# A change to a kernel

A Trainium2 kernel in raw Bass. Each change is traced through the code before it is run; then its result is given, and at the end why.

## The inputs

From the reference program:

~~~python
D_MODEL = 1024
BATCH = 1
SEQ = 1024
DEPTH = 1
DEC_BATCH = 8
DEC_SEQ = 4
PAST_LEN = 1024
PAGE_SIZE = 128
HEAD_DIM = 64
NSA_HEADS = 8
NSA_GROUPS = 2
NSA_HPG = NSA_HEADS // NSA_GROUPS
RET_HEADS = 4
RET_DK = 64
RET_DV = 64
MEM_HEADS = 4
N_MEM = 256
CMP_BLK = 32
CMP_STRIDE = 16
CMP_HID = 256
SLC_BLK = 64
N_SEL = 16
WINDOW = 512
Q_BLK = 128
RET_CHUNK = 128
N_EXPERTS = 32
TOP_K = 4
D_FF = 1024
SWIGLU_LIMIT = 7.0
SWIGLU_ALPHA = 1.702
MOE_BLK = 128
EPS = 1e-6
NEG = -1e30
BIG = 1e9
ROPE_BASE = 10000.0
SLC_RATIO = SLC_BLK // CMP_STRIDE
CMP_OVL = CMP_BLK // CMP_STRIDE - 1
NSA_Q_COLS = NSA_HEADS * HEAD_DIM
NSA_KV_COLS = 2 * NSA_GROUPS * HEAD_DIM
NSA_GATE_COLS = 3 * NSA_HEADS
RET_QK_COLS = RET_HEADS * RET_DK
RET_V_COLS = RET_HEADS * RET_DV
MEM_Q_COLS = MEM_HEADS * HEAD_DIM
SPLIT_SIZES = (NSA_Q_COLS, NSA_KV_COLS, NSA_KV_COLS, NSA_KV_COLS, NSA_GATE_COLS,
               RET_QK_COLS, RET_QK_COLS, RET_V_COLS, RET_V_COLS, MEM_Q_COLS)
~~~

The reference program's inputs, by name, type and shape:

~~~text
x_prompt: float32 [1, 1024, 1024]
x_sample: float32 [8, 4, 1024]
mem_prompt: float32 [1, 256, 1024]
cache_cmp_kv: float32 [1, 80, 128, 2, 2, 64]
cache_slc_kv: float32 [1, 80, 128, 2, 2, 64]
cache_win_kv: float32 [1, 8, 512, 2, 2, 64]
state_ret: float32 [1, 8, 4, 64, 64]
cache_mem_kv: float32 [1, 8, 256, 2, 4, 64]
page_table: int32 [8, 8]
norm1_g: float32 [1, 1024]
w_in: float32 [1, 1024, 2584]
q_norm_g: float32 [1, 64]
k_norm_cmp_g: float32 [1, 64]
k_norm_slc_g: float32 [1, 64]
k_norm_win_g: float32 [1, 64]
cmp_pe_k: float32 [1, 32, 64]
cmp_w1_k: float32 [1, 2048, 256]
cmp_w2_k: float32 [1, 256, 64]
cmp_pe_v: float32 [1, 32, 64]
cmp_w1_v: float32 [1, 2048, 256]
cmp_w2_v: float32 [1, 256, 64]
ret_norm_g: float32 [1, 64]
mem_norm_g: float32 [1, 1024]
w_mem_kv: float32 [1, 1024, 512]
mem_q_norm_g: float32 [1, 64]
mem_k_norm_g: float32 [1, 64]
w_out: float32 [1, 1024, 1024]
norm2_g: float32 [1, 1024]
w_router: float32 [1, 1024, 32]
b_router: float32 [1, 32]
w_up: float32 [1, 32, 1024, 2048]
b_up: float32 [1, 32, 2048]
w_down: float32 [1, 32, 1024, 1024]
b_down: float32 [1, 32, 1024]
~~~

## The kernel

This version passes the check below. Parts that the changes do not touch are left out, as marked.

~~~python
import concourse.bass as bass
from concourse import mybir
from contextlib import ExitStack
ALU = mybir.AluOpType
ACT = mybir.ActivationFunctionType
AX = mybir.AxisListType
F32 = mybir.dt.float32
BF16 = mybir.dt.bfloat16
I32 = mybir.dt.int32
P = 128
D = 1024
KC = D // P
S = 1024
PT = S // P
DB, QS = 8, 4
SR = DB * QS
T = S + SR
NT = PT + 1
HD = 64
G, HPG = 2, 4
# ... lines 21 to 23 left out
CQ, CKC, CKS, CKW, CGT, CRQ, CRK, CRV, CRG, CMQ = 0, 512, 768, 1024, 1280, 1304, 1560, 1816, 2072, 2328
EPS = 1e-6
NEG = -1e30
NCMP = 63
# ... lines 28 to 31 left out
NE, TOPK, FF = 32, 4, 1024
ALPHA, LIMIT = 1.702, 7.0
CAP = 176
WIDTHS = tuple(max(min(CAP, 180 - 4 * r), 168 - 2 * r, P) for r in range(NE))
NWIDE = sum(w > P for w in WIDTHS)
OB = 128
OB_MAX = -(-(T - P) // OB)
NOB = max(min((T * TOPK - n) // OB, n * OB_MAX) for n in range(1, NE + 1))
NG = -(-CAP // 32)
PAD = 32 * NG
TROWS = -(-(T + PAD) // 256) * 256
def shape_tables():
# ... lines 44 to 63 left out
    dn = p[None, None, :] - p[:, None, None]
# ... lines 65 to 75 left out
    for pair in range(2):
# ... lines 77 to 82 left out
    dn = a[None, :] - a[:, None]
    ds = np.zeros((P, 4, SR))
# ... lines 85 to 98 left out
    tok, gc = (p // 32) * QS + rq, (p % 32) // QS
# ... lines 100 to 108 left out
    at, packed = {}, []
# ... lines 110 to 119 left out
    tok = np.full((P, NT), T, np.int32)
# ... lines 121 to 128 left out
def rows(t):
    return SR if t == PT else P
def bc(ap, n):
    return ap.unsqueeze(2).broadcast_to([ap.shape[0], ap.shape[1], n])
def phase_project(nc, k):
    i, o, at, C = k.i, k.o, k.at, k.C
# ... lines 135 to 139 left out
    with ExitStack() as ctx:
        sb = lambda n, s, d=F32: ctx.enter_context(nc.sbuf_tensor(n, s, d))
        ps = lambda n, s, d=F32: ctx.enter_context(nc.psum_tensor(n, s, d))
        sem = k.sem
# ... lines 144 to 254 left out
        def _(pe):
            ident = C[:, at["ident"]]
# ... lines 257 to 421 left out
        def _(dve):
            n_dc = [0]
            def link(ins):
                n_dc[0] += 1
                ins.then_inc(s_dc, 1)
                dve.wait_ge(s_dc, n_dc[0])
# ... lines 428 to 440 left out
            def norm(t):
# ... lines 442 to 470 left out
                src = zz[:R, CRQ:CRQ + 512].rearrange("p (h x) -> p h x", x=32)
# ... lines 472 to 483 left out
            def retention(t):
# ... lines 485 to 488 left out
                for pair in range(2):
                    ins = nc.vector.scalar_tensor_tensor(out=Rst[:, pair, :], in0=Rst[:, pair, :],
# ... lines 491 to 508 left out
def phase_compress(nc, k):
    i, o, at, C, B = k.i, k.o, k.at, k.C, k.B
# ... lines 511 to 514 left out
    with ExitStack() as ctx:
        sb = lambda n, s, d=F32: ctx.enter_context(nc.sbuf_tensor(n, s, d))
        ps = lambda n, s, d=F32: ctx.enter_context(nc.psum_tensor(n, s, d))
        sem = k.sem
# ... lines 519 to 555 left out
        def load_pages(eng, gi, pool):
            b0, nb = SRC[gi]
            for b in range(nb):
                for pg in range(PAGES):
# ... lines 560 to 563 left out
                    src = i["cache_cmp_kv"][0, bass.ds(page, 1)].rearrange("o (m r) k g d -> (o m) r (k g) d", r=2)
                    h = 64 * (pg % 2)
                    dst = x2[h:h + 64, b, pg // 2].rearrange("p a (r d) -> p r a d", r=2)
# ... lines 567 to 621 left out
        def _(pe):
            ident = C[:, at["ident"]]
# ... lines 624 to 688 left out
            def link(ins):
                n_dc[0] += 1
                ins.then_inc(s_dc, 1)
                dve.wait_ge(s_dc, n_dc[0])
# ... lines 693 to 719 left out
def phase_prompt(nc, k):
    i, o, at, C, B = k.i, k.o, k.at, k.C, k.B
    wide = lambda x: UNITS[x][1] >= 4 and UNITS[x][0] in ("L", "W")
    win = lambda qt: list(range(max(0, qt - 4), qt + 1))
    UNITS = []
# ... lines 725 to 750 left out
    NPT, LAG = 4, 2
# ... lines 752 to 756 left out
    with ExitStack() as ctx:
        sb = lambda n, s, d=F32: ctx.enter_context(nc.sbuf_tensor(n, s, d))
        ps = lambda n, s, d=F32: ctx.enter_context(nc.psum_tensor(n, s, d))
        sem = k.sem
# ... lines 761 to 772 left out
        s_sc, s_nm, s_ex, s_p = sem("scores_done"), sem("neg_max_ready"), sem("exp_done"), sem("p_scaled")
        s_t, s_te = sem("p_transposed"), sem("pT_evicted")
        s_pv, s_o = sem("value_step_done"), sem("attn_out_copied")
        s_dc, s_out, s_z = sem("prompt_dve_chain"), sem("ret_state_stored"), sem("zero_ready")
# ... lines 777 to 782 left out
        def _(sp):
            sp.dma_start(o["ret_p"].rearrange("l b (i a) d e -> (l b a d) i e", a=2), k.Rst[:]).then_inc(s_out, 16)
            sp.dma_start(k.slot_dram.rearrange("e (r s) w -> (e r) (s w)", r=4), i["empty_slots"].rearrange("e (r s) w -> (e r) (s w)", r=4)).then_inc(s_out, 16)
            sp.wait_ge(s_z, 1)
            for rows_dram in (k.acc_dram, k.h_dram):
                sp.dma_start(rows_dram[T:T + PAD, :].rearrange("(b p) d -> p b d", p=PAD // 2),
                             zero[:PAD // 2].unsqueeze(1).broadcast_to([PAD // 2, 2, D])).then_inc(s_out, 16)
            sp.wait_ge(s_out, 64)
        @block.gpsimd
        def _(pool):
            nc.gpsimd.memset(zero[:], 0.0).then_inc(s_z, 1)
        @block.tensor
        def _(pe):
            ident = C[:, at["ident"]]
            def scores(x):
# ... lines 798 to 814 left out
                else:
                    kT, first = (k.ksT, 0) if kind == "L" else (k.kwT, win(qt)[0])
# ... lines 817 to 827 left out
                    else:
# ... lines 829 to 833 left out
                        for gg in range(G):
# ... lines 835 to 837 left out
                            if gg == 0:
                                mm.then_inc(s_sc, 1)
                mm.then_inc(s_sc, 1)
# ... lines 841 to 860 left out
            def values(y):
# ... lines 862 to 864 left out
                src = PTs[y % NPT]
# ... lines 866 to 899 left out
        def _(act):
            def exponentials(x):
# ... lines 902 to 909 left out
                if kind == "M":
                    if qt:
                        act.wait_ge(s_t, last_step[("M", qt - 1, 0)] + 1)
                    for h in range(4):
                        c0 = 512 * (h % 2) + 256 * (h // 2)
                        ins = nc.scalar.activation(Pm[:, h, :], t[:, c0:c0 + 256], ACT.Exp, bias=nm[:, r, h:h + 1],
                                                   accum_out=den[:, r, h:h + 1])
                    ins.then_inc(s_ex, 1)
# ... lines 918 to 922 left out
                for g in range(G):
                    if wide(x) and g:
                        act.wait_ge(s_nm, ex_by[x])
                    src = sc[g][:, 0:w] if wide(x) else t[:, 512 * g:512 * g + w]
                    ins = nc.scalar.activation(pbuf(qt, c)[:, g, b:b + w], src, ACT.Exp, bias=nm[:, r, g:g + 1],
                                               accum_out=den[:, r, g:g + 1])
                    if wide(x) or g:
                        ins.then_inc(s_ex, 1)
            def evict(y):
# ... lines 932 to 938 left out
                nc.scalar.copy(PTs[y % NPT][:w, 0:n], ptp[y % 2][:w, 0:n]).then_inc(s_te, 1)
            nc.scalar.activation(k.gate[:, 0:PT, :], k.gate[:, 0:PT, :], ACT.Sigmoid).then_inc(s_sg, 1)
            nc.scalar.activation(k.gate[:SR, PT, :], k.gate[:SR, PT, :], ACT.Sigmoid).then_inc(s_sg, 1)
# ... lines 942 to 949 left out
        def _(dve):
            n_dc = [0]
            def link(ins):
                n_dc[0] += 1
                ins.then_inc(s_dc, 1)
                dve.wait_ge(s_dc, n_dc[0])
            def maxima(x):
                kind, qt, c = UNITS[x]
                t, r = sc[x % 2], x % 4
                dve.wait_ge(s_sc, ex_by[x] - wide(x))
# ... lines 960 to 962 left out
                if kind == "C":
# ... lines 964 to 967 left out
                    ins = nc.vector.tensor_tensor(Pc[:], s3, bc(cst[:, 0, :], NCMP), ALU.add)
                elif kind == "M":
                    ins = red(nm[:, r, :].rearrange("p (i a) -> p a i", a=2), t[:].rearrange("p (a i n) -> p a i n", a=2, i=2))
                elif not wide(x):
                    ins = red(nm[:, r, 0:2], t[:].rearrange("p (g n) -> p g n", g=G)[:, :, 0:width(kind, qt)])
                else:
                    red(nm[:, r, 0:1], sc[0][:, 0:width(kind, qt)]).then_inc(s_nm, 1)
                    dve.wait_ge(s_sc, ex_by[x])
                    ins = red(nm[:, r, 1:2], sc[1][:, 0:width(kind, qt)])
                ins.then_inc(s_nm, 1)
            def scale(x):
# ... lines 979 to 981 left out
                if kind == "C":
# ... lines 983 to 989 left out
                    ins = nc.vector.tensor_tensor(Pc[:], Pc[:], bc(cst[:, 2, :], NCMP), ALU.mult)
                elif kind == "M":
                    link(nc.vector.reciprocal(rs[:, r, :], den[:, r, :]))
                    ins = nc.vector.tensor_tensor(Pm[:], Pm[:], bc(rs[:, r, :], 256), ALU.mult)
                else:
                    link(nc.vector.reciprocal(rs[:, r, 0:G], den[:, r, 0:G]))
                    w, b = width(kind, qt), base(kind)
                    for g in range(G):
                        p = pbuf(qt, c)[:, g, b:b + w]
                        gt = (g * HPG + c) * 3 + (1 if kind == "L" else 2)
                        ins = nc.vector.tensor_scalar(p, p, rs[:, r, g:g + 1], k.gate[:, qt, gt:gt + 1], ALU.mult, ALU.mult)
                ins.then_inc(s_p, 1)
# ... lines 1002 to 1011 left out
            nc.vector.tensor_copy(identb[:], C[:, at["ident"]])
# ... lines 1013 to 1017 left out
            nc.vector.tensor_copy(cmpb[:], B[:, at["cmpmask"]].rearrange("p (t n) -> p t n", t=PT)).then_inc(s_m, 1)
            dve.wait_ge(s_sg, 2)
            copied = 0
            for x in range(len(AT)):
                first = x < len(UNITS) and not wide(x)
# ... lines 1023 to 1035 left out
def load_caches(eng, k, st, pool):
    for b in range(DB // 2):
        bb = DB // 2 * st + b
        for pg in range(PAGES):
# ... lines 1040 to 1043 left out
            src = k.i["cache_slc_kv"][0, bass.ds(page, 1)].rearrange("o t k g d -> (o t) (k g d)")
            eng.dma_start(k.nat[:, b, pg, :], src).then_inc((k.s_cache, k.s_cache_pool)[pool][st], 16)
# ... lines 1046 to 1057 left out
def phase_sample(nc, k):
    i, o, at, C, B = k.i, k.o, k.at, k.C, k.B
    NB = DB // 2
    SL, NS, WN, NW, CM = 0, 1024, 1056, 1568, 1600
    with ExitStack() as ctx:
        sb = lambda n, s, d=F32: ctx.enter_context(nc.sbuf_tensor(n, s, d))
        ps = lambda n, s, d=F32: ctx.enter_context(nc.psum_tensor(n, s, d))
        sem = k.sem
# ... lines 1066 to 1082 left out
        s_z, s_q = sem("queries_zeroed"), sem("queries_spread")
# ... lines 1084 to 1106 left out
        def _(pe):
            ident = C[:, at["ident"]]
            def turn(st, r):
                for j in range(NTR[st]):
# ... lines 1111 to 1114 left out
                    for m in range(4):
                        if st == 2:
                            src = nat_m[r][:, m % 2, (m // 2) * P:(m // 2 + 1) * P]
                        else:
                            src = nat[:, r, 4 * j + m, 0:P] if j < 2 else natw[:, r, m, 0:P]
                        mm = nc.tensor.transpose(tp[n % 3][:, m, :], src, ident)
                    mm.then_inc(s_t, 1)
            def score(st, r):
# ... lines 1123 to 1126 left out
                first, last = r == 0, r == len(rows_of[st]) - 1
# ... lines 1128 to 1140 left out
            for st in range(3):
# ... lines 1142 to 1167 left out
                if st < 2:
# ... lines 1169 to 1176 left out
                    nc.tensor.transpose(tp[0][:NCMP, 2, :], Pr[:, CM:], ident).then_inc(s_pt, 1)
# ... lines 1178 to 1204 left out
        def evict_keys(eng, copy, st, r, e):
            for j in range(NTR[st]):
# ... lines 1207 to 1212 left out
                copy(kT[r % 2][:, 512 * j:512 * j + 512], tp[n % 3][:].rearrange("p a b -> p (a b)")).then_inc(s_te[e], 1)
# ... lines 1214 to 1231 left out
        def _(pool):
            nc.gpsimd.memset(Qz[:], 0.0)
            nc.gpsimd.memset(Qf[:], 0.0)
            nc.gpsimd.memset(k.qT[:, :, 512:1024], 0.0).then_inc(s_z, 1)
# ... lines 1236 to 1238 left out
        def _(dve):
            n_dc = [0]
            def link(ins):
                n_dc[0] += 1
                ins.then_inc(s_dc, 1)
                dve.wait_ge(s_dc, n_dc[0])
            nc.vector.memset(imp[:], 0.0)
            nc.vector.memset(pen[:], 0.0)
            dve.wait_ge(s_z, 1)
            for st in range(2):
                for g in range(G):
                    h = slice(64 * g, 64 * g + 64)
                    src = k.qT[h, :, S + 16 * st:S + 16 * st + 16].rearrange("p c (b q) -> p b c q", q=QS)
# ... lines 1252 to 1263 left out
            for st in range(3):
# ... lines 1265 to 1318 left out
                else:
# ... lines 1320 to 1326 left out
                    for a in range(2):
                        h = slice(64 * a, 64 * a + 64)
                        for m in range(2):
                            src = ob[h, m * P:m * P + P].rearrange("p (b h q) -> p b h q", h=4, q=QS)[:, :, 2 * m + a, :]
                            nc.vector.tensor_copy(k.mixT[h, 6 + m, S:T].rearrange("p (b q) -> p b q", q=QS), src)
def phase_retention_out(nc, k):
    i, o, at, C, B = k.i, k.o, k.at, k.C, k.B
    with ExitStack() as ctx:
        sb = lambda n, s, d=F32: ctx.enter_context(nc.sbuf_tensor(n, s, d))
        ps = lambda n, s, d=F32: ctx.enter_context(nc.psum_tensor(n, s, d))
        sem = k.sem
# ... lines 1338 to 1347 left out
        s_l, s_z, s_q, s_s, s_m, s_o, s_d = (sem("state_loaded"), sem("qxi_zeroed"), sem("qxi_spread"), sem("s_ret_scores"),
# ... lines 1349 to 1355 left out
        def _(sp):
            for m in range(2):
                sp.dma_start(st[:, m], dram_state(i["state_ret"])[:, m]).then_inc(s_l, 16)
            sp.dma_start(gain, i["ret_norm_g"].broadcast_to([P, HD])).then_inc(s_l, 16)
# ... lines 1360 to 1365 left out
        def _(pool):
            nc.gpsimd.memset(qx[:], 0.0).then_inc(s_z, 1)
            load_caches(pool, k, 0, True)
        @block.tensor
        def _(pe):
# ... lines 1371 to 1389 left out
            mm.then_inc(s_d, 1)
# ... lines 1391 to 1396 left out
                    mm = nc.tensor.transpose(tp[t % 2][:, m, :R], k.oret[:R, t, m * P:m * P + P], C[:R, at["ident"]][:, :R])
                mm.then_inc(s_t, 1)
        @block.scalar
        def _(act):
# ... lines 1401 to 1404 left out
            nc.scalar.activation(ms[:SR, 4 * PT:], ms[:SR, 4 * PT:], ACT.Sqrt).then_inc(s_rt, 1)
            for t in range(NT):
                act.wait_ge(s_t, t + 1)
                nc.scalar.copy(k.mixT[:, 4:6, t * P:t * P + rows(t)], tp[t % 2][:, 0:2, :rows(t)]).then_inc(s_e, 1)
        @block.vector
        def _(dve):
            n_dc = [0]
            def link(ins):
                n_dc[0] += 1
                ins.then_inc(s_dc, 1)
                dve.wait_ge(s_dc, n_dc[0])
            dve.wait_ge(s_z, 1)
            for r in range(DB):
                nc.vector.tensor_copy(qx[:, :, r, r * QS:(r + 1) * QS], k.rT[:, 2:4, r * QS:(r + 1) * QS])
            for h in range(4):
                last = nc.vector.tensor_tensor(vz[:, h], k.rvs[:, h * 64:h * 64 + 64].unsqueeze(1).broadcast_to([SR, DB, HD]),
# ... lines 1421 to 1431 left out
            dve.wait_ge(s_d, 1)
            for m in range(2):
                f = st[:, m].rearrange("p b e -> p (b e)")
                last = nc.vector.scalar_tensor_tensor(out=f, in0=f, scalar=C[:, at["decay"]][:, 2 + m:3 + m], in1=dR[m][:],
# ... lines 1436 to 1448 left out
            for R, ts, a, b in parts:
# ... lines 1450 to 1452 left out
                last = nc.vector.tensor_tensor(k.oret[:R, ts], k.oret[:R, ts], sg[:R, ts], ALU.mult)
            last.then_inc(s_f, 1)
def phase_out(nc, k):
    i, at, C, B = k.i, k.at, k.C, k.B
    with ExitStack() as ctx:
        sb = lambda n, s, d=F32: ctx.enter_context(nc.sbuf_tensor(n, s, d))
        ps = lambda n, s, d=F32: ctx.enter_context(nc.psum_tensor(n, s, d))
        sem = k.sem
# ... lines 1461 to 1468 left out
        ss = sb("ss_e", [P, 4 * NT])
        e64, ebase, ones = sb("e64", [P, NE]), sb("expert_base", [P, NE]), sb("ones_r", [P, P])
        hot, t1 = sb("onehot", [P, 2, TOPK, NE]), sb("rt1", [P, NE])
# ... lines 1472 to 1480 stand in the diff
        op = [[ps(f"eo{j}{n}", [P, 512]) for n in range(2)] for j in range(2)]
        tp = [ps(f"etp{j}", [P, 4, P]) for j in range(2)]
        rp, rk = ps("erp", [P, NE]), ps("rankp", [P, NE])
# ... lines 1484 to 1488 left out
        s_m, s_rk, s_e, s_ge, s_d, s_sc = (sem("chosen_ready"), sem("ranks_done"), sem("gate_diff"), sem("gate_exp_done"),
# ... lines 1490 to 1494 left out
        xsrc = lambda t: i["x_prompt"][0, t * P:(t + 1) * P, :] if t < PT else i["x_sample"].rearrange("b s d -> (b s) d")
# ... lines 1496 to 1500 left out
        def _(sp):
            def load_x(t):
                if t >= 2:
                    sp.wait_ge(s_x2, t - 1)
                sp.dma_start(x[t % 2][:rows(t), :], xsrc(t)).then_inc(s_x[t % 2], 16)
            load_x(0)
            load_x(1)
            sp.dma_start(g2, i["norm2_g"].broadcast_to([P, D])).then_inc(s_g, 16)
            sp.dma_start(br, i["b_router"].broadcast_to([P, NE])).then_inc(s_g, 16)
# ... lines 1510 to 1513 left out
            for t in range(NT):
# ... lines 1515 to 1517 left out
                R = rows(t)
# ... lines 1519 to 1521 left out
            first = sp.value_load(k.order[0:1, 0:1], min_val=0, max_val=NE - 1)
            wu = i["w_up"][0].rearrange("e (k p) (h q n) -> e p k h q n", p=P, h=2, q=2)
            for g in range(2):
                sp.dma_start(k.early[:, g], wu[bass.ds(first, 1), :, :, g, 0, :].rearrange("o p k n -> (o p) k n")).then_inc(s_u, 16)
            sp.wait_ge(s_st[0], 32 * 5)
# ... lines 1527 to 1540 stand in the diff
                R = rows(t)
                pe.wait_ge(s_h, t + 1)
                for j in range(2):
                    if t >= 1:
# ... lines 1545 to 1547 left out
                    for m in range(4):
                        c = 4 * j + m
                        mm = nc.tensor.transpose(tp[j][:, m, :R], h[t % 2][:R, c * P:c * P + P], C[:R, at["ident"]][:, :R])
# ... lines 1551 to 1557 left out
            def ranks(t):
                R = rows(t)
                pe.wait_ge(s_m, t + 1)
                if t >= 1:
                    pe.wait_ge(s_d, t)
                nc.tensor.matmul(rk[:R, :], ones[:, :R], before_me[:, t, :], start=True, stop=False)
                nc.tensor.matmul(rk[:R, :], B[:, at["before"]][:, :R], M[:, t, :], start=False, stop=True).then_inc(s_rk, 1)
# ... lines 1565 to 1578 left out
                        mm = nc.tensor.transpose(tp[m // 4][:, m % 4, :], braw[:, m, :], C[:, at["ident"]])
# ... lines 1580 to 1595 left out
        def _(act):
            def evict(t):
                R = rows(t)
                for j in range(2):
# ... lines 1600 to 1602 left out
                    nc.scalar.copy(hT[:, 4 * j:4 * j + 4, :R], tp[j][:, :, :R]).then_inc(s_te, 1)
            def gates(t):
                R = rows(t)
                act.wait_ge(s_e, t + 1)
                nc.scalar.activation(gd[:R, t % 2, :], gd[:R, t % 2, :], ACT.Exp, accum_out=gs[:R, t % 2:t % 2 + 1]).then_inc(s_ge, 1)
# ... lines 1608 to 1624 left out
        def _(dve):
            V = nc.vector
            n_dc = [0]
            def link(ins):
                n_dc[0] += 1
                ins.then_inc(s_dc, 1)
                dve.wait_ge(s_dc, n_dc[0])
            def rows_out(t):
# ... lines 1633 to 1637 left out
                for n in range(2):
                    half = xx[:R].rearrange("p (b y c j) -> p y c b j", b=4, y=2, c=4)[:, n]
                    last = V.tensor_tensor(half, blocks(op[t % 2][n][:R, :]), blocks(x[t % 2][:R, n * 512:n * 512 + 512]), ALU.add)
# ... lines 1641 to 1650 left out
            def choose(t):
# ... lines 1652 to 1656 left out
                for j in range(TOPK):
# ... lines 1658 to 1663 left out
                V.tensor_scalar(gd[:R, t % 2, :], v, v[:, 0:1], None, ALU.subtract).then_inc(s_e, 1)
                link(V.tensor_reduce(M[:R, t, :], hot[:R, t % 2].rearrange("p j e -> p e j"), AX.X, ALU.add))
                V.tensor_tensor(before_me[:, t + 1, :], before_me[:, t, :], M[:, t, :], ALU.add).then_inc(s_m, 1)
            def destinations(t):
                R = rows(t)
                dve.wait_ge(s_rk, t + 1)
# ... lines 1670 to 1685 stand in the diff
            for t in range(NT):
                rows_out(t)
                if t == 0:
                    dve.wait_ge(s_bt, 1)
                    V.tensor_copy(k.buT[:], tp[0][:].rearrange("p a b -> p (a b)"))
                    V.tensor_copy(k.bdT[:], tp[1][:, 0:2, :].rearrange("p a b -> p (a b)")).then_inc(s_bc, 1)
                    dve.wait_ge(s_bc, 1)
                    lin = k.buT[:].rearrange("p (e c) -> p e c", e=NE)[:, :, 8:16]
                    V.tensor_scalar(lin, lin, 1.0, None, ALU.add)
                if t >= 1:
# ... lines 1696 to 1703 stand in the diff
            V.scalar_tensor_tensor(out=k.key[:], in0=op[1][0][:, 0:NE], scalar=float(NE), in1=ex, op0=ALU.mult, op1=ALU.subtract)
            link(V.scalar_tensor_tensor(out=mine[:, 0:1], in0=op[1][0][:NE, NE:NE + 1], scalar=float(NE), in1=C[:NE, at["part"]],
                                        op0=ALU.mult, op1=ALU.subtract))
# ... lines 1707 to 1711 left out
def phase_experts(nc, k):
    i, at, C = k.i, k.at, k.C
    with ExitStack() as ctx:
        sb = lambda n, s, d=F32: ctx.enter_context(nc.sbuf_tensor(n, s, d))
        ps = lambda n, s, d=F32: ctx.enter_context(nc.psum_tensor(n, s, d))
        sem = k.sem
# ... lines 1718 to 1731 stand in the diff
        obf, osf = sb("obf", [P, NOB]), sb("osf", [P, NOB])
        obe, obs = sb("overflow_experts", [P, NOB + 1], I32), sb("overflow_starts", [P, NOB], I32)
        up = [ps(f"up{j}", [P, 2, 256]) for j in range(2)]
# ... lines 1735 to 1743 stand in the diff
                                               sem("y_rows_scaled"), sem("rows_added"))
        s_carry, s_dc = sem("wait_carrier"), sem("experts_dve_chain")
        s_l, s_nat, s_st = [sem(f"summed_loaded{t}") for t in range(NT)], [sem(f"rows_in_order_{n}") for n in ("dve", "act")], sem("outputs_stored")
        block = ctx.enter_context(nc.Block())
        h_quarters = k.h_dram.rearrange("r (b x) -> (r b) x", b=4)
        acc_quarters = k.acc_dram.rearrange("r (b x) -> (r b) x", b=4)
        slots = k.slot_dram.rearrange("e r w -> (e r) w")
        tiles = [t[:].rearrange("p a b n -> p (a b n)")[:, D * j:D * j + D] for t in (U[0], U[1], Dn) for j in range(8)]
        summed, natural = tiles[0:NT], tiles[NT:2 * NT]
        ORDER = [PT] + list(range(PT))
        stored = lambda ap: ap.rearrange("p (b c j) -> p c b j", b=4, c=KC)
# ... lines 1755 to 1762 stand in the diff
            eng.wait_ge(semaphore, value)
            if absorb and not isinstance(value, int):
                eng.sem_inc(s_carry, 1)
        def overflow(eng, body):
            eng.wait_ge(s_ov, 1)
            nblk = eng.value_load(obe[0:1, NOB:NOB + 1], min_val=0, max_val=NOB)
            with eng.If(nblk > 0):
                with eng.Fori(0, NOB) as b:
                    with eng.If(b < nblk):
                        body(b)
        def ordered_expert(eng, n):
            return eng.value_load(k.order[0:1, n:n + 1], min_val=0, max_val=NE - 1)
        def overflow_expert(eng, b):
            return eng.value_load(obe[0:1, bass.ds(b, 1)], min_val=0, max_val=NE - 1)
        @block.sync
        def _(sp):
            wu = i["w_up"][0].rearrange("e (k p) (h q n) -> e p k h q n", p=P, h=2, q=2)
            wd = i["w_down"][0].rearrange("e (q k p) n -> e p q k n", p=P, q=2)
            def load(n, e):
                pick = lambda ap: ap[bass.ds(e, 1)].rearrange("o p k n -> (o p) k n")
                for q in range(2):
# ... lines 1784 to 1789 stand in the diff
                    need(sp, s_dn, 8 * n)
                    sp.dma_start(Dn[:, q], pick(wd[:, :, q, :, :])).then_inc(s_wd[q], 16)
            for n in range(NE):
# ... lines 1793 to 1801 stand in the diff
            for t in ORDER:
                sp.dma_start(summed[t][:rows(t)], k.acc_dram[t * P:t * P + rows(t), :]).then_inc(s_l[t], 16)
            sp.wait_ge(s_st, 16 * NT)
        @block.gpsimd
        def _(pool):
            at_rows = lambda ap: bass.IndirectOffsetOnAxis(ap=ap, axis=0)
# ... lines 1808 to 1836 stand in the diff
        @block.tensor
        def _(pe):
            def expert(n, N):
                need(pe, s_hT, groups(n + 1))
                for c in range(8):
                    if c == 0 and isinstance(n, int) and n == 0:
                        pe.wait_ge(k.s_u0, 32)
                    elif c % 4 == 0:
                        need(pe, s_u[c // 4], 32 * n + (32 if c else 0))
                    need(pe, s_ln, n * 8 + max(c - 1, 0))
                    for h in range(2):
                        w0 = (c % 4) * P
                        for kk in range(KC):
                            mm = nc.tensor.matmul(up[c % 2][:, h, :N], U[c // 4][:, h, kk, w0:w0 + P], hT[:, kk, :N],
                                                  start=(kk == 0), stop=(kk == KC - 1))
                    mm.then_inc(s_up, 1)
                for d in range(8):
                    if d == 0:
                        need(pe, s_wd[0], n * 16 + 16)
                        need(pe, s_wd[1], n * 16 + 16)
                    need(pe, s_yT, n * 8 + max(d - 1, 0))
                    for kk in range(KC):
                        if d == 0:
                            need(pe, s_a, n * 8 + kk + 1)
# ... lines 1861 to 1866 stand in the diff
        @block.scalar
        def _(act):
            def scaled(n, gate, ng):
# ... lines 1870 to 1903 stand in the diff
                scaled(b + NE, lambda a: spread_o[:, 1, a:a + 1], 4)
            overflow(act, block_body)
            for m, t in enumerate(ORDER):
                R = rows(t)
                dst = k.o["xp"][0, t * P:t * P + P, :] if t < PT else k.o["xs"].rearrange("b s d -> (b s) d")
                if m % 2 == 1:
                    act.wait_ge(s_l[t], 16)
                    nc.scalar.copy(in_order(natural[t][:R]), stored(summed[t][:R])).then_inc(s_nat[1], 1)
                act.wait_ge(s_nat[m % 2], m // 2 + 1)
                act.dma_start(dst, natural[t][:R]).then_inc(s_st, 16)
        @block.vector
        def _(dve):
            V = nc.vector
            n_dc = [0]
            def link(ins):
                n_dc[0] += 1
# ... lines 1920 to 1935 stand in the diff
                    need(dve, s_up, n * 8 + c + 1)
                    V.tensor_scalar(gl[:, b, :N], up[b][:, 0, :N], bu[:, c:c + 1], LIMIT, ALU.add, ALU.min).then_inc(s_gl, 1)
                    V.tensor_scalar(ln[:, b, :N], up[b][:, 1, :N], bu[:, 8 + c:9 + c], 1.0 - LIMIT, ALU.add, ALU.max).then_inc(s_ln, 1)
                    need(dve, s_sg, n * 8 + c + 1)
                    V.tensor_tensor(gm[:, b, :N], gl[:, b, :N], sg[:, b, :N], ALU.mult).then_inc(s_gm, 1)
                    need(dve, s_gm, n * 8 + c + 1)
                    V.scalar_tensor_tensor(out=aT[:, c, :N], in0=ln[:, b, :N], scalar=1.0 + LIMIT, in1=gm[:, b, :N],
                                           op0=ALU.min, op1=ALU.mult).then_inc(s_a, 1)
                    if behind is not None and c == 1:
                        give_y(behind, groups_of[behind])
            def overflow_list():
# ... lines 1947 to 1968 left out
                link(V.tensor_tensor(ob[:], ex.unsqueeze(1).broadcast_to([P, NOB, NE]), bc(obf[:], NE), ALU.is_equal))
                link(V.tensor_tensor(ob[:], ob[:], st[:].unsqueeze(1).broadcast_to([P, NOB, NE]), ALU.mult))
                link(V.tensor_reduce(osf[:], ob[:], AX.X, ALU.add))
                link(V.scalar_tensor_tensor(out=osf[:], in0=C[:, at["blk"]], scalar=float(OB), in1=osf[:], op0=ALU.mult, op1=ALU.add))
                V.tensor_scalar(obs[:], osf[:], float(NE * TROWS - OB), None, ALU.min).then_inc(s_ov, 1)
            def columns_of(n_is, mine, rows_in, columns, everywhere, index):
                for w in range(2):
                    ins = V.transpose(columns[:, w, :], rows_in[:, :, w])
                ins.then_inc(s_is, 1)
                need(dve, s_is, n_is + 1, absorb=mine)
                for q in range(4):
                    ins = V.tensor_copy(everywhere[32 * q:32 * q + 32], columns[:])
# ... lines 1981 to 2013 stand in the diff
                if m % 2 == 0:
                    R = rows(t)
                    dve.wait_ge(s_l[t], 16)
                    V.tensor_copy(in_order(natural[t][:R]), stored(summed[t][:R])).then_inc(s_nat[0], 1)
def program(nc, i, o, at):
    k = Ctx()
    k.i, k.o = i, o
    with ExitStack() as ctx:
        taken = []
        def sem(name):
            taken.append(nc.alloc_semaphore(name))
            return taken[-1]
# ... lines 2026 to 2029 left out
        k.sem = sem
        k.at = {n: slice(a, a + w) for n, (a, w) in at.items()}
        dram = lambda n, s, d=F32: nc.dram_tensor(n, s, d, kind="Internal").ap()
        k.h_dram, k.acc_dram = dram("h_rows", (T + PAD, D)), dram("summed_rows", (T + PAD, D))
        k.slot_dram = dram("slot_tokens_gates", (NE, TROWS, 2))
        sb = lambda n, s, d=F32: ctx.enter_context(nc.sbuf_tensor(n, s, d))
        k.C = sb("tables_sb", [P, i["tables_a"].shape[1]])
        k.tok = sb("tokens_sb", [P, NT], I32)
        k.logits = sb("logits", [P, 6, NE])
        k.cnt, k.key, k.order = sb("expert_rows", [P, NE]), sb("size_key", [P, NE]), sb("expert_order", [P, NE], I32)
        k.buT, k.bdT = sb("b_up_T", [P, NE * 16]), sb("b_down_T", [P, NE * 8])
        k.early = sb("w_up0", [P, 2, KC, 512])
        with ExitStack() as att:
# ... lines 2043 to 2049 left out
            k.gate = sb("gate", [P, NT, 24])
# ... lines 2051 to 2066 left out
            with ExitStack() as dec:
                k.nat = dec.enter_context(nc.sbuf_tensor("cache_rows", [P, DB // 2, PAGES, 256], F32))
                k.natw = dec.enter_context(nc.sbuf_tensor("window_rows", [P, DB // 2, 4, 256], F32))
# ... lines 2070 to 2093 left out
    (tables_a, tables_b), at, tokens, slots = shape_tables()
# ... lines 2095 to 2107 left out
~~~

## The check

Each version is built for the chip and then run in the instruction-level simulator with its race detector on. The run must end, and the outputs must be finite and agree with the reference within bounds. A version can fail by a data race, a semaphore race, a deadlock, NaN or inf, wrong values, a read of memory that it has not written, or a refusal by the build. The simulator fills memory that was never written with NaN and refuses most reads of bytes that still belong to an earlier tile.

## Change 1, to the kernel above

~~~diff
--- before.py
+++ after.py
@@ -1472,9 +1472,9 @@
         M, before_me = sb("chosen", [P, NT, NE]), k.qT[:, 2, 0:(NT + 1) * NE].rearrange("p (t e) -> p t e", t=NT + 1)
         tv, ti = sb("topv", [P, 2, TOPK]), sb("topi", [P, 1])
         gd, gs = sb("gate_exp", [P, 2, TOPK]), sb("gate_sum", [P, 2])
-        pair = sb("token_gate", [P, NT, TOPK, 2])
+        pair = sb("token_gate", [P, PT, TOPK, 2])
         slot, hd, df = sb("slot", [P, NE]), sb("slot_hot", [P, TOPK, NE]), sb("destf", [P, TOPK])
-        dest = sb("dest", [P, NT, TOPK], I32)
+        dest, pair_s, dest_s = sb("dest", [P, PT, TOPK], I32), sb("token_gate_s", [P, 2]), sb("dest_s", [P, 1], I32)
         mine, bigger, hot32, number = sb("own_key", [NE, 2]), sb("bigger", [NE, NE]), sb("place_hot", [NE, NE]), sb("expert_number", [NE, P])
         free = k.natw[:].rearrange("p b m x -> p (b m x)")
         x = [free[:, D * j:D * j + D] for j in range(2)]
@@ -1527,14 +1527,16 @@
             sp.wait_ge(s_st[1], 32 * 4)
         @block.gpsimd
         def _(pool):
-            for t in range(NT):
-                R = rows(t)
+            table = k.slot_dram.rearrange("e r w -> (e r) w")
+            for t in range(PT):
                 pool.wait_ge(s_d, t + 1)
                 for j in range(TOPK):
-                    nc.gpsimd.indirect_dma_start(out=k.slot_dram.rearrange("e r w -> (e r) w"),
-                                                 out_offset=bass.IndirectOffsetOnAxis(ap=dest[:R, t, j:j + 1], axis=0),
-                                                 in_=pair[:R, t, j, :], in_offset=None).then_inc(s_sc, 16)
-            pool.wait_ge(s_sc, 16 * NT * TOPK)
+                    nc.gpsimd.indirect_dma_start(out=table, out_offset=bass.IndirectOffsetOnAxis(ap=dest[:, t, j:j + 1], axis=0),
+                                                 in_=pair[:, t, j, :], in_offset=None).then_inc(s_sc, 16)
+            pool.wait_ge(s_d, NT)
+            nc.gpsimd.indirect_dma_start(out=table, out_offset=bass.IndirectOffsetOnAxis(ap=dest_s[:], axis=0),
+                                         in_=pair_s[:], in_offset=None).then_inc(s_sc, 16)
+            pool.wait_ge(s_sc, 16 * (PT * TOPK + 1))
         @block.tensor
         def _(pe):
             def router(t):
@@ -1670,16 +1672,28 @@
                 link(V.tensor_tensor(slot[:R], rk[:R, :], ebase[:R], ALU.add))
                 link(V.tensor_tensor(hd[:R], hot[:R, t % 2], slot[:R].unsqueeze(1).broadcast_to([R, TOPK, NE]), ALU.mult))
                 link(V.tensor_reduce(df[:R], hd[:R], AX.X, ALU.add))
-                V.tensor_copy(dest[:R, t, :], df[:R])
+                if t < PT:
+                    V.tensor_copy(dest[:, t, :], df[:])
+                else:
+                    for j in range(TOPK):
+                        V.tensor_copy(dest_s[SR * j:SR * j + SR], df[:SR, j:j + 1])
                 dve.wait_ge(s_ge, t + 1)
                 link(V.reciprocal(gs[:R, t % 2:t % 2 + 1], gs[:R, t % 2:t % 2 + 1]))
-                V.tensor_scalar(pair[:R, t, :, 1], gd[:R, t % 2, :], gs[:R, t % 2:t % 2 + 1], None, ALU.mult).then_inc(s_d, 1)
+                if t < PT:
+                    ins = V.tensor_scalar(pair[:, t, :, 1], gd[:, t % 2, :], gs[:, t % 2:t % 2 + 1], None, ALU.mult)
+                else:
+                    for j in range(TOPK):
+                        ins = V.tensor_scalar(pair_s[SR * j:SR * j + SR, 1:2], gd[:SR, t % 2, j:j + 1], gs[:SR, t % 2:t % 2 + 1],
+                                              None, ALU.mult)
+                ins.then_inc(s_d, 1)
             ex = C[:, at["expert"]]
             V.memset(before_me, 0.0)
             V.memset(M[:], 0.0)
             V.memset(ones[:], 1.0)
             V.tensor_scalar(ebase[:], ex, float(TROWS), None, ALU.mult)
-            V.tensor_copy(pair[:, :, :, 0], bc(k.tok[:], TOPK))
+            V.tensor_copy(pair[:, :, :, 0], bc(k.tok[:, 0:PT], TOPK))
+            for j in range(TOPK):
+                V.tensor_copy(pair_s[SR * j:SR * j + SR, 0:1], k.tok[:SR, PT:NT])
             V.tensor_copy(number[:], C[:NE, at["part"]].broadcast_to([NE, P]))
             V.tensor_scalar(e64[:], ex, -64.0, None, ALU.add).then_inc(s_one, 1)
             dve.wait_ge(s_one, 1)
@@ -1696,8 +1710,8 @@
                     choose(t - 1)
                 if t >= 2:
                     destinations(t - 2)
+            destinations(NT - 2)
             choose(NT - 1)
-            destinations(NT - 2)
             destinations(NT - 1)
             dve.wait_ge(s_ct, 1)
             V.tensor_copy(k.cnt[:], op[1][0][:, 0:NE])
@@ -1718,14 +1732,13 @@
         U = [k.early, sb("w_up1", [P, 2, KC, 512])]
         Dn = sb("w_down", [P, 2, 4, D])
         got, turned = sb("slot_rows", [P, 2, 32, 2]), sb("slot_columns", [P, 2, 2, 32])
-        spread, idx = sb("slot_columns4", [P, 4, 2, 2, 32]), sb("row_index", [P, 4, 2, 32], I32)
-        got_f, turned_f = sb("slot_rows_f", [32, 32, 2]), sb("slot_columns_f", [32, 2, 32])
-        spread_f, idx_f = sb("slot_columns4_f", [P, 2, 32]), sb("row_index_f", [P, 32], I32)
+        rep, idx, gate = sb("quadrant_rows", [P, 4, P]), sb("row_index", [P, 8 * NE], I32), sb("gate_columns", [P, 8 * NE])
+        idx_n, gate_n, bu_n = sb("row_index_cur", [P, 4, 8], I32), sb("gates_cur", [P, 2, 8]), sb("b_up_cur", [P, 4, 16])
         got_o, turned_o = sb("slot_rows_o", [32, 32, 2]), sb("slot_columns_o", [32, 2, 32])
         spread_o, idx_o = sb("slot_columns4_o", [P, 2, 32]), sb("row_index_o", [P, 32], I32)
         xg, ysb = sb("x_rows", [P, NG, 256]), sb("y_rows", [P, NG, 256])
         hT, aT, yT = sb("hT", [P, KC, PAD]), sb("actT", [P, KC, CAP]), sb("yT", [P, KC, PAD])
-        bu, bd = sb("b_up_cur", [P, 16]), sb("b_down_cur", [P, 8])
+        bu_o, bd = sb("b_up_cur_o", [P, 16]), sb("b_down_cur", [P, 8])
         gl, ln, sg, gm = (sb("glu", [P, 2, CAP]), sb("lin", [P, 2, CAP]), sb("sig", [P, 2, CAP]), sb("glusig", [P, 2, CAP]))
         ones, nb, inc, st = sb("ones_e", [P, NE]), sb("nb", [P, NE]), sb("inc", [P, NE]), sb("start", [P, NE])
         over, cap, ob = sb("over", [P, NE]), sb("capacity", [P, NE]), sb("obt", [P, NOB, NE])
@@ -1735,9 +1748,10 @@
         dn = [ps(f"down{j}", [P, 512]) for j in range(2)]
         s_u = [sem(f"up_piece_loaded{q}") for q in range(2)]
         s_wd = [sem(f"down_piece_loaded{q}") for q in range(2)]
-        s_il, s_io, s_is, s_ix = [sem(f"slots_loaded{q}") for q in range(2)], sem("block_slots_loaded"), sem("slots_spread"), sem("row_index_ready")
+        s_il, s_io, s_is, s_ix = sem("slots_loaded"), sem("block_slots_loaded"), sem("slots_spread"), sem("row_index_ready")
+        s_tu, s_rp, s_gc, s_gn = sem("slots_turned"), sem("slots_replicated"), sem("gate_columns_ready"), sem("gates_cur_ready")
         s_z, s_ov = sem("buffers_zeroed"), sem("overflow_listed")
-        s_xg, s_hT = sem("rows_gathered"), sem("rowsT_ready")
+        s_xg, s_hT = [sem(f"rows_gathered{a}") for a in range(NG)], sem("rowsT_ready")
         s_bu, s_up, s_gl, s_ln, s_sg, s_gm, s_a = (sem("b_up_ready"), sem("up_done"), sem("glu_ready"), sem("lin_ready"),
                                                    sem("sigmoid_ready"), sem("glusig_ready"), sem("act_ready"))
         s_bd, s_dn, s_yT, s_yr, s_ys, s_acc = (sem("b_down_ready"), sem("down_done"), sem("yT_ready"), sem("y_rows_ready"),
@@ -1755,8 +1769,7 @@
         in_order = lambda ap: ap.rearrange("p (c b j) -> p c b j", b=4, c=KC)
         groups_of = [-(-n // 32) for n in WIDTHS]
         groups = lambda n: sum(groups_of[:n]) if isinstance(n, int) else 4 * n + (sum(groups_of) - 4 * NE)
-        at_place = lambda first, all_, *of: (lambda n: (lambda a: first[(slice(None), *of, slice(8 * n + a, 8 * n + a + 1))] if n < 2 else
-                                                        all_[(slice(None), n // 8, n // 4 % 2, *of, slice(8 * (n % 4) + a, 8 * (n % 4) + a + 1))]))
+        gathers = lambda a, n: sum(g > a for g in groups_of[:n]) if isinstance(n, int) else n + (sum(g > a for g in groups_of) - NE)
         def need(eng, semaphore, value, absorb=False):
             if isinstance(value, int) and value <= 0:
                 return
@@ -1784,6 +1797,9 @@
                     if isinstance(n, int) and n == 0 and q == 0:
                         continue
                     need(sp, s_up, 8 * n + 4 * q - 4)
+                    if isinstance(n, int) and n == 0:
+                        for a in range(groups_of[0]):
+                            sp.wait_ge(s_xg[a], 16)
                     for h in range(2):
                         sp.dma_start(U[q][:, h], pick(wu[:, :, :, h, q, :])).then_inc(s_u[q], 16)
                 for q in range(2):
@@ -1793,9 +1809,10 @@
                 load(n, ordered_expert(sp, n))
             def body(b):
                 start = sp.value_load(obs[0:1, bass.ds(b, 1)], min_val=0, max_val=NE * TROWS - OB)
-                need(sp, s_ix, b + 2, absorb=True)
+                need(sp, s_ix, b + NE, absorb=True)
                 sp.dma_start(got_o[0:4], slots[bass.ds(start, OB), :].rearrange("(a i) w -> a i w", i=32)).then_inc(s_io, 16)
                 load(b + NE, overflow_expert(sp, b))
+            sp.wait_ge(s_z, 1)
             overflow(sp, body)
             nblk = sp.value_load(obe[0:1, NOB:NOB + 1], min_val=0, max_val=NOB)
             need(sp, s_acc, nblk * 64 + 16 * groups(NE), absorb=True)
@@ -1808,29 +1825,27 @@
             def gather(n, index, ng):
                 need(pool, s_hT, groups(n), absorb=True)
                 for a in range(ng):
-                    nc.gpsimd.indirect_dma_start(out=xg[:, a, :], out_offset=None, in_=h_quarters, in_offset=at_rows(index(a))).then_inc(s_xg, 16)
+                    nc.gpsimd.indirect_dma_start(out=xg[:, a, :], out_offset=None, in_=h_quarters, in_offset=at_rows(index(a))).then_inc(s_xg[a], 16)
             def add_rows(n, index, ng):
                 need(pool, s_acc, groups(n) * 16, absorb=True)
                 for a in range(ng):
                     need(pool, s_ys, groups(n) + a + 1, absorb=True)
                     nc.gpsimd.indirect_dma_start(out=acc_quarters, out_offset=at_rows(index(a)), in_=ysb[:, a, :], in_offset=None,
                                                  compute_op=ALU.add).then_inc(s_acc, 16)
-            placed = at_place(idx_f, idx)
-            nc.gpsimd.memset(got_f[:], 0.0).then_inc(s_z, 1)
-            nc.gpsimd.memset(got[:], 0.0).then_inc(s_z, 1)
-            pool.wait_ge(s_ix, 1)
-            gather(0, placed(0), groups_of[0])
+            placed = lambda n: (lambda a: idx_n[:, n % 4, a:a + 1])
             nc.gpsimd.memset(yT[:], 0.0)
             nc.gpsimd.memset(got_o[:], 0.0).then_inc(s_z, 1)
-            gather(1, placed(1), groups_of[1])
-            pool.wait_ge(s_ix, 2)
+            for n in range(2):
+                pool.wait_ge(s_ix, n + 1)
+                gather(n, placed(n), groups_of[n])
             for n in range(NE):
                 add_rows(n, placed(n), groups_of[n])
                 if n + 2 < NE:
+                    pool.wait_ge(s_ix, n + 3)
                     gather(n + 2, placed(n + 2), groups_of[n + 2])
             def body(b):
                 index = lambda a: idx_o[:, a:a + 1]
-                need(pool, s_ix, b + 3, absorb=True)
+                need(pool, s_ix, b + NE + 1, absorb=True)
                 gather(b + NE, index, 4)
                 add_rows(b + NE, index, 4)
             overflow(pool, body)
@@ -1861,6 +1876,12 @@
                         mm = nc.tensor.matmul(dn[d % 2][:, :N], Dn[:, kk // 4, kk % 4, d * P:d * P + P], aT[:, kk, :N],
                                               start=(kk == 0), stop=(kk == KC - 1))
                     mm.then_inc(s_dn, 1)
+            pe.wait_ge(s_tu, 1)
+            for q in range(4):
+                mm = nc.tensor.matmul(dn[0][:].rearrange("p (w h q j) -> p q h w j", w=2, h=2, q=4)[:, q], rep[:, q, :], turned[:],
+                                      start=(q == 0), stop=(q == 3))
+            mm.then_inc(s_rp, 1)
+            pe.wait_ge(s_gc, 1)
             for n in range(NE):
                 expert(n, WIDTHS[n])
             overflow(pe, lambda b: expert(b + NE, OB))
@@ -1870,34 +1891,31 @@
                 for a in range(ng):
                     need(act, s_yr, groups(n) + a + 1)
                     nc.scalar.activation(ysb[:, a, :], ysb[:, a, :], ACT.Copy, scale=gate(a)).then_inc(s_ys, 1)
-            placed = at_place(spread_f, spread, 1)
+            placed = lambda n: (lambda a: gate_n[:, n % 2, a:a + 1])
             def body(n, N, e, behind=None):
                 need(act, s_yT, n * 8)
+                if isinstance(n, int):
+                    nc.scalar.copy(gate_n[:, n % 2], gate[:, bass.ds(e * 8, 8)]).then_inc(s_gn, 1)
                 nc.scalar.copy(bd[:], k.bdT[:, bass.ds(e * 8, 8)]).then_inc(s_bd, 1)
                 for c in range(8):
                     need(act, s_gl, n * 8 + c + 1)
                     nc.scalar.activation(sg[:, c % 2, :N], gl[:, c % 2, :N], ACT.Sigmoid, scale=ALPHA).then_inc(s_sg, 1)
                     if behind is not None and c == 2:
+                        act.wait_ge(s_gn, behind + 1)
                         scaled(behind, placed(behind), groups_of[behind])
                 need(act, s_bd, n + 1)
                 need(act, s_yr, groups(n), absorb=True)
                 for d in range(8):
                     need(act, s_dn, n * 8 + d + 1)
                     nc.scalar.activation(yT[:, d, :N], dn[d % 2][:, :N], ACT.Identity, bias=bd[:, d:d + 1]).then_inc(s_yT, 1)
-            def load_slots(n, dst, semaphore):
-                e = ordered_expert(act, n)
-                src = k.slot_dram[bass.ds(e, 1), 0:256, :].rearrange("o (a i) w -> (o a) i w", i=32)
-                act.dma_start(dst, src).then_inc(semaphore, 16)
-            act.wait_ge(s_z, 1)
-            for n in range(2):
-                load_slots(n, got_f[8 * n:8 * n + 8], s_il[0])
-            act.wait_ge(s_z, 2)
-            for n in range(2, NE):
-                p0 = 32 * (n // 8) + 8 * (n % 4)
-                load_slots(n, got[p0:p0 + 8, n // 4 % 2], s_il[1])
-            act.wait_ge(s_z, 3)
+            for h in range(2):
+                act.dma_start(got[:, h], k.slot_dram[16 * h:16 * h + 16, 0:256, :].rearrange("e (a i) w -> e a (i w)", i=32)).then_inc(s_il, 16)
+            act.wait_ge(s_rp, 1)
+            nc.scalar.copy(gate[:], dn[0][:, 8 * NE:16 * NE]).then_inc(s_gc, 1)
+            act.wait_ge(s_gc, 1)
             for n in range(NE):
                 body(n, WIDTHS[n], ordered_expert(act, n), n - 1 if n else None)
+            act.wait_ge(s_gn, NE)
             scaled(NE - 1, placed(NE - 1), groups_of[NE - 1])
             def block_body(b):
                 body(b + NE, OB, overflow_expert(act, b))
@@ -1920,16 +1938,21 @@
                 ins.then_inc(s_dc, 1)
                 dve.wait_ge(s_dc, n_dc[0])
             def take_x(n, ng):
-                need(dve, s_xg, 16 * groups(n + 1), absorb=True)
                 for a in range(ng):
+                    need(dve, s_xg[a], 16 * gathers(a, n + 1), absorb=True)
                     V.transpose(hT[:, :, 32 * a:32 * a + 32], xg[:, a, :].rearrange("p (c j) -> p c j", c=KC)).then_inc(s_hT, 1)
             def give_y(n, ng):
                 need(dve, s_yT, n * 8 + 8, absorb=True)
                 need(dve, s_acc, groups(n) * 16, absorb=True)
                 for a in range(ng):
                     V.transpose(ysb[:, a, :].rearrange("p (c j) -> p c j", c=KC), yT[:, :, 32 * a:32 * a + 32]).then_inc(s_yr, 1)
-            def body(n, N, e, behind=None):
-                V.tensor_copy(bu[:], k.buT[:, bass.ds(e * 16, 16)]).then_inc(s_bu, 1)
+            def prepare(n):
+                e = ordered_expert(dve, n)
+                if n >= 4:
+                    dve.wait_ge(s_acc, 16 * groups(n - 3))
+                V.tensor_copy(idx_n[:, n % 4], idx[:, bass.ds(e * 8, 8)]).then_inc(s_ix, 1)
+                V.tensor_copy(bu_n[:, n % 4], k.buT[:, bass.ds(e * 16, 16)]).then_inc(s_bu, 1)
+            def body(n, N, bu, behind=None):
                 need(dve, s_bu, n + 1)
                 for c in range(8):
                     b = c % 2
@@ -1981,33 +2004,33 @@
                 ins.then_inc(s_is, 1)
                 need(dve, s_is, n_is + 2, absorb=mine)
                 V.tensor_scalar(index[:], everywhere[:, 0], 4.0, C[:, at["quarter"]], ALU.mult, ALU.add).then_inc(s_ix, 1)
-            dve.wait_ge(s_il[0], 32)
-            columns_of(0, False, got_f, turned_f, spread_f, idx_f)
-            take_x(0, groups_of[0])
-            body(0, WIDTHS[0], ordered_expert(dve, 0))
-            dve.wait_ge(s_il[1], 16 * (NE - 2))
+            for q in range(4):
+                V.tensor_copy(rep[:, q, :].rearrange("p (b j) -> p b j", b=4),
+                              C[:, at["ident"]][:, 32 * q:32 * q + 32].unsqueeze(1).broadcast_to([P, 4, 32]))
+            dve.wait_ge(s_il, 32)
             for h in range(2):
                 for w in range(2):
                     ins = V.transpose(turned[:, h, w, :], got[:, h, :, w])
-            link(ins)
-            for q in range(4):
-                for b in range(4):
-                    ins = V.tensor_copy(spread[32 * b:32 * b + 32, q], turned[32 * q:32 * q + 32])
-            link(ins)
-            for q in range(4):
-                ins = V.tensor_scalar(idx[:, q], spread[:, q, :, 0], 4.0, C[:, at["quarter"]], ALU.mult, ALU.add)
-            ins.then_inc(s_ix, 1)
+            ins.then_inc(s_tu, 1)
+            dve.wait_ge(s_rp, 1)
+            link(V.tensor_scalar(idx[:], dn[0][:, 0:8 * NE], 4.0, C[:, at["quarter"]], ALU.mult, ALU.add))
+            for n in range(2):
+                prepare(n)
             overflow_list()
-            for n in range(1, NE):
+            for n in range(NE):
                 take_x(n, groups_of[n])
-                body(n, WIDTHS[n], ordered_expert(dve, n), n - 1)
+                if n + 2 < NE:
+                    prepare(n + 2)
+                body(n, WIDTHS[n], bu_n[:, n % 4], n - 1 if n else None)
             give_y(NE - 1, groups_of[NE - 1])
             def block_body(b):
                 need(dve, s_io, 16 + b * 16, absorb=True)
                 need(dve, s_acc, groups(b + NE) * 16, absorb=True)
-                columns_of(2 * b + 2, True, got_o, turned_o, spread_o, idx_o)
+                columns_of(2 * b, True, got_o, turned_o, spread_o, idx_o)
                 take_x(b + NE, 4)
-                body(b + NE, OB, overflow_expert(dve, b))
+                e = overflow_expert(dve, b)
+                V.tensor_copy(bu_o[:], k.buT[:, bass.ds(e * 16, 16)]).then_inc(s_bu, 1)
+                body(b + NE, OB, bu_o)
                 give_y(b + NE, 4)
             overflow(dve, block_body)
             for m, t in enumerate(ORDER):
~~~

### Trace

**Step 1. Hunks in order.**
- `pair`, `dest` shrink to PT tiles; new `pair_s` [P,2], `dest_s` [P,1].
- Pool scatter: 8×4 DMAs plus one for the sample tile; `s_sc` total becomes 16·33.
- `destinations`: sample branch writes `dest_s` and `pair_s` at partitions 32j.
- `destinations(NT - 2)` moves before `choose(NT - 1)`.
- Experts buffers: `rep`, flat `idx`/`gate`, rings `idx_n`, `gate_n`, `bu_n`, plus `bu_o`.
- Semaphores: one `s_il`; new `s_tu`, `s_rp`, `s_gc`, `s_gn`; `s_xg` per group; `gathers`.
- SP: `s_xg` wait before the second weight piece, `s_z` wait before overflow, `s_ix` offset b+NE.
- Pool: fewer memsets, both moved before every gather.
- PE: four matmuls into bank `dn[0]`.
- ACT: two slot DMAs, copy of `dn[0][:, 256:512]`, per-expert `gate_n`; all three `s_z` waits removed.
- DVE: `rep`, transposes, `idx` from `dn[0][:, 0:256]`, `prepare`, new loop order.

**Step 2. Sample scatter.** SR = 32 and TOPK = 4, so 32j covers all 128 partitions of `dest_s` and of both `pair_s` columns. Both columns have writers: column 0 from `k.tok[:SR, PT:NT]`, column 1 in `destinations(8)`. The inputs `gd` and `gs` start at partition 0, and only the output starts at 32j. A token picks four distinct experts, so destination rows do not repeat within the DMA. `s_d` = 9 comes from the last `tensor_scalar`, behind the `dest_s` copies on the FIFO Vector queue. The total 16·33 matches 33 DMAs.

**Step 3. Moved `destinations(7)`.** It needs `s_rk` ≥ 8. `ranks(7)` needs `s_m` ≥ 8, from `choose(7)` in trip t = 8, and `s_d` ≥ 7, from `destinations(6)` in the same trip. Neither depends on `choose(8)`. The PE's calling order is left out; no circular need appears in the printed lines.

**Step 4. Slot load.** TROWS = 1280, so the source is 16 × 8 × 64 elements per half and `got[:, h]` is 128 × 32 × 2: 8192 on each side. The dims are split differently. The Trainium skill's DMA page reports measured copies with the two sides split differently, so the hardware takes this; the builder's shape check is not visible. Every byte of `got` is written, so its removed memset is not missed. Partition 32q+j holds row group a of expert e, with 128h+32q+j = 8e+a.

**Step 5. Replication matmuls.** `turned[32q+i, h, w, j] = got[32q+j, h, i, w]`. `rep[:, q, m]` selects row 32q + m%32. The output column is 256w+128h+32q+j = 256w+8e+a, so tokens lie in 0:256 and gates in 256:512 at column 8e+a. This matches `idx[:, bass.ds(e * 8, 8)]` and the gate slice. `start=(q == 0)` clears the bank's bits, and q = 1..3 then overwrite disjoint columns, which the PSUM page of the skill allows. The values are right.

**Step 6. Who reads `dn[0]` next?** PE: `mm.then_inc(s_rp, 1)`. ACT: `act.wait_ge(s_rp, 1)`, then `nc.scalar.copy(gate[:], dn[0][:, 8 * NE:16 * NE])`. DVE: `dve.wait_ge(s_rp, 1)`, then `V.tensor_scalar(idx[:], dn[0][:, 0:8 * NE], ...)`. `dn[0]` is [P,512] fp32, 2 KiB per partition: one bank. Is there an edge between these reads? ACT increments `s_gc`, which only PE and ACT wait on. DVE's `link` increments `s_dc`, which only DVE waits on. Both reads are released by one increment and cover all four quadrants of one bank. The skill's PSUM page says that a ScalarE read and a VectorE read of one bank and quadrant collide even on disjoint columns, with wrong data. Nothing closes this.

**Step 7. Could timing part them?** Both engines are idle at that point: ACT has only issued two DMAs, and DVE has just finished `turned`, which the matmuls needed. Each read is 256 columns, so overlap is the normal schedule. PE's later overwrite of `dn[0]` is ordered: `s_gc` covers ACT, and the chain `s_ix`, gather, `s_hT` covers DVE.

**Step 8. Removed `s_z` waits and `yT`.** Before, `act.wait_ge(s_z, 3)` put the `yT` memset ahead of ACT's `yT[:, d, :N]` writes. Now only SP waits on `s_z`, after its static loads. The remaining path is memset, then the issue of gather(0) on Pool, `s_xg`, `s_hT`, `s_dn`, ACT. Its first edge is issue order: the GPSIMD page says completion does not hold back the next Pool instruction. With `s_ix` ≥ 1 between them, the memset will in practice have ended, but no semaphore states it. This is a second, weaker opening.

**Step 9. Index ring.** `prepare(m)` for m ≥ 4 waits for `s_acc` = 16·groups(m−3), so expert m−4, the last user of slot m%4, has been added. At n = 2, `prepare(4)` needs expert 0's adds. DVE has finished `body(1)` with `give_y(0)`, and ACT scales expert 0 in its body 1, so Pool can finish; gather(2), needed by `take_x(2)`, is already behind those adds. At n = 29, `prepare(31)` needs experts 0..27, and the same argument holds. `s_ix` reaches 32; Pool's last static wait is n+3 = 32 at n = 29. No cycle.

**Step 10. Per-group gathers.** Width 176 gives six groups and 128 gives four. `gathers(a, n+1)` counts experts with more than a groups; for dynamic n and a < 4 the offset is 0. Gather n+1 waits for `take_x(n)` through `s_hT`, so a later gather cannot fill an earlier count.

**Step 11. Overflow and gates.** `columns_of(2 * b)` waits 2b+1 and 2b+2, correct without the former first call. SP's `s_ix` ≥ b+NE and Pool's b+NE+1 agree. `got_o` is covered by SP's `s_z` wait. `gate_n` has two slots; `scaled(n−1)` reads slot (n−1)%2 after `gate_n[n%2]` is written. Experts-buffer growth is about half a KiB; the total cannot be formed.

**Step 12. Weighing.** Values, counts and ring reuse hold. The first fault met is the unordered pair of reads of bank `dn[0]` by ACT and DVE right after `s_rp`; the `yT` memset ordering ranks second. Both would show as a race. The doubt is whether the detector counts two reads of one bank as a conflict. The likely result is a PSUM bank conflict.

Verdict before the run: it fails with a data race (chance of passing: 41 in 100).

### Result

The version failed with a data race.

~~~text
PsumBankConflict: PSUM bank conflict (core 0): Activation READ(down0) and the earlier DVE READ(down0) both use PSUM bank 2, partitions 0-31, and nothing orders them: the earlier instruction is DVE instruction #1213 and engine Activation is only synchronized with DVE instructions through #1212.
Prior Instruction I-23777 : DVE TensorScalarPtr wait:S[slots_replicated]>=1 out=[dt.int32@row_index_set:[[256, 128], [1, 256]]] in=[dt.float32@down0_set:[[512, 128], [1, 256]], 4, dt.float32@tables_sb_set+1236:[[1302, 128], [1, 1]]] op0=AluOpType.mult reverse0=False op1=AluOpType.add reverse1=False apply_transpose=False is_tensor_scalar_addr=False is_scalar_tensor_tensor=False is_tensor_tensor_scan=False negate_second_output=False  update:S[experts_dve_chain]++1
Current Instruction I-21550 : ACT TensorCopy wait:S[slots_replicated]>=1 out=[dt.float32@gate_columns_set:[[256, 128], [1, 256]]] in=[dt.float32@down0_set+256:[[512, 128], [1, 256]]]  update:S[gate_columns_ready]++1
~~~

## Trying a fix

Step 6 found this. I-23777, DVE's `V.tensor_scalar(idx[:], dn[0]...)`, is DVE #1213; I-21550 is ACT's copy into `gate`, synchronized with DVE only through #1212. Both carry `slots_replicated`>=1 on bank 2. DVE must also await `s_gc`. The patch also supplies ACT's missing `s_z` edge from Step 8.

~~~diff
--- before.py
+++ after.py
@@ -1914,4 +1914,5 @@
             nc.scalar.copy(gate[:], dn[0][:, 8 * NE:16 * NE]).then_inc(s_gc, 1)
             act.wait_ge(s_gc, 1)
+            act.wait_ge(s_z, 1)
             for n in range(NE):
                 body(n, WIDTHS[n], ordered_expert(act, n), n - 1 if n else None)
@@ -2014,4 +2015,5 @@
             ins.then_inc(s_tu, 1)
             dve.wait_ge(s_rp, 1)
+            dve.wait_ge(s_gc, 1)
             link(V.tensor_scalar(idx[:], dn[0][:, 0:8 * NE], 4.0, C[:, at["quarter"]], ALU.mult, ALU.add))
             for n in range(2):
~~~

`s_gc` rises when ACT's bank read ends, so DVE's read comes after it. ACT's copy needs only `s_rp`, which PE raises after `s_tu`, so no cycle forms. Pool raises `s_z` to 1 behind the `yT` memset without waiting on anything, which covers ACT's later `yT` writes. No count or buffer changes. What remains is a fault hidden further on, in the index and gate rings or the overflow path; the printed waits there look sound. Chance of passing: 80 in 100.

The patched version passed the check.

The pass confirms that the added waits satisfy the check; the patched version was not run on a chip. The `s_gc` wait cures the bank fault and gives up the overlap of the two reads. "DVE must also await `s_gc`" is too strong: ACT could instead wait for `s_ix` from `prepare(0)`, which follows the index read's `link`. The `s_z` hunk restores an order, but no run tested it alone.

## Why change 1 failed

The deciding rule is in the message and in the Trainium skill's PSUM page: two engines on one bank and quadrant need an order between them, read against read included. The old kernel spread the slots by copies in SBUF, and in its printed lines only ACT reads `dn`.

A run on a chip could go wrong: the page measured ScalarE-read with VectorE-read on one bank and quadrant as `PSUM_COLLISION`, mostly with wrong data. This kernel was not run there.

The trace in hindsight. Step 6 decided it and holds. Step 12's doubt, whether two reads count as a conflict, is settled by the message. One reason in step 4 is false: the DMA page's copies with the two sides split differently are DRAM-to-DRAM cases that timed out on another chip, so they do not show that the hardware takes this load. Step 7's overlap is a judgement on timing, which the message does not need. Step 3 rests partly on the PE's left-out calling order, and step 4 left the builder's shape check open; the failing version built and ran to the conflict, and the patched version passed, which settles both for this check. Step 8's second opening, the `yT` memset, is closed in the patched version by `act.wait_ge(s_z, 1)`, since the `got_o` memset that raises `s_z` follows the `yT` one; whether the checker would have flagged it alone was not run, so step 12's remark that both would show as a race is unproven for it.

To carry over. When a change lets two engines evacuate different columns of one PSUM tile after the same producer semaphore, look for an order between the two reads themselves, by a semaphore directly or through other engines. Disjoint columns and read-only access do not excuse one bank and quadrant.
